# A change to a kernel

A Trainium2 kernel in raw Bass. Each change is traced through the code before it is run; then its result is given, and at the end why.

## The inputs

From the reference program:

~~~python
D_MODEL = 1024
BATCH = 1
SEQ = 256
DEPTH = 2
A_HEADS = 8
A_HEAD_DIM = 64
A_ROT_DIM = A_HEAD_DIM // 4
A_WIDTH = A_HEADS * A_HEAD_DIM
MOBA_BLOCK = 256
MOBA_TOPK = 3
MOBA_Q_CHUNK = 16
B_HEADS = 8
B_NOPE_DIM = 64
B_ROPE_DIM = 32
B_QK_DIM = B_NOPE_DIM + B_ROPE_DIM
B_V_DIM = 64
B_WIDTH = B_HEADS * B_V_DIM
B_Q_RANK = 384
B_KV_RANK = 256
ATTN_Q_BLOCK = 128
ROPE_THETA = 500000.0
N_BRANCH = 2
EPS = 1e-6
NEG = -1e30
D_FF = 2816
N_EXPERTS = 8
EXPERT_TOPK = 2
N_DENSE = (DEPTH + 1) // 2
N_MOE = DEPTH // 2
IN_SPLITS = (A_WIDTH, A_WIDTH, A_WIDTH, B_Q_RANK, B_KV_RANK, B_ROPE_DIM, N_BRANCH * D_MODEL)
IN_WIDTH = sum(IN_SPLITS)
SPLIT_IDX = tuple(int(v) for v in np.cumsum(IN_SPLITS)[:-1])
kernel_name = "hybrid_moba_mla_gated_moe_block"
_drawn_inputs = setup_inputs
def setup_inputs(seed: int = 0) -> dict:
    key = jax.random.key(seed)
    ks = jax.random.split(key, 24)
    f32 = jnp.float32
    def w(k, shape, fan_in):
        return jax.random.normal(k, shape, f32) * (fan_in ** -0.5)
    def g(k, shape):
        return 1.0 + 0.1 * jax.random.normal(k, shape, f32)
    return {
        "x": jax.random.normal(ks[0], (BATCH, SEQ, D_MODEL), f32),
        "attn_norm": g(ks[1], (DEPTH, D_MODEL)),
        "w_in": w(ks[2], (DEPTH, D_MODEL, IN_WIDTH), D_MODEL),
        "moba_q_norm": g(ks[3], (DEPTH, A_HEAD_DIM)),
        "moba_k_norm": g(ks[4], (DEPTH, A_HEAD_DIM)),
        "mla_cq_norm": g(ks[5], (DEPTH, B_Q_RANK)),
        "w_uq": w(ks[6], (DEPTH, B_Q_RANK, B_HEADS * B_QK_DIM), B_Q_RANK),
        "mla_ckv_norm": g(ks[7], (DEPTH, B_KV_RANK)),
        "w_ukv": w(ks[8], (DEPTH, B_KV_RANK, B_HEADS * (B_NOPE_DIM + B_V_DIM)), B_KV_RANK),
        "mla_q_norm": g(ks[9], (DEPTH, B_QK_DIM)),
        "mla_k_norm": g(ks[10], (DEPTH, B_QK_DIM)),
        "w_branch_a": w(ks[11], (DEPTH, A_WIDTH, D_MODEL), A_WIDTH),
        "w_branch_b": w(ks[12], (DEPTH, B_WIDTH, D_MODEL), B_WIDTH),
        "w_out": w(ks[13], (DEPTH, D_MODEL, D_MODEL), D_MODEL),
        "ffn_norm": g(ks[14], (DEPTH, D_MODEL)),
        "dense_w_gate_up": w(ks[15], (N_DENSE, D_MODEL, 2 * D_FF), D_MODEL),
        "dense_w_down": w(ks[16], (N_DENSE, D_FF, D_MODEL), D_FF),
        "router_w": w(ks[17], (N_MOE, D_MODEL, N_EXPERTS), D_MODEL),
        "expert_w_gate_up": w(ks[18], (N_MOE, N_EXPERTS, D_MODEL, 2 * D_FF), D_MODEL),
        "expert_w_down": w(ks[19], (N_MOE, N_EXPERTS, D_FF, D_MODEL), D_FF),
    }
def setup_inputs(seed=0):
    import zlib
    import numpy as np
    out = dict(_drawn_inputs(seed))
    spreads = {}
    factors = {}
    for name, (base, spread) in spreads.items():
        noise = np.random.default_rng([zlib.crc32(name.encode()), seed]).standard_normal(out[name].shape)
        drawn = base * np.exp(spread * noise) if base else spread * noise
        out[name] = __import__('jax').numpy.asarray(drawn.astype(out[name].dtype))
    for name, factor in factors.items():
        out[name] = (out[name] * factor).astype(out[name].dtype)
    return out
~~~

## The kernel

This version passes the check below. Parts that the changes do not touch are left out, as marked.

~~~python
import math
from contextlib import ExitStack
import numpy as np
import concourse.bass as bass
from concourse import mybir
F32 = mybir.dt.float32
F32R = mybir.dt.float32r
I32 = mybir.dt.int32
BF16 = mybir.dt.bfloat16
ALU = mybir.AluOpType
ACT = mybir.ActivationFunctionType
AX_X = mybir.AxisListType.X
P = 128
D = 1024
T = 256
NT = T // P
DT = D // P
DEPTH = 2
EPS = 1e-6
NEG = -1e30
THETA = 500000.0
HEADS = 8
A_DIM, A_ROT = 64, 16
B_NOPE, B_ROT, B_V = 64, 32, 64
B_DIM = B_NOPE + B_ROT
WIDTH = HEADS * A_DIM
Q_RANK, KV_RANK = 384, 256
LOW = Q_RANK + KV_RANK + B_ROT
OFF_Q, OFF_K, OFF_V, OFF_LOW = 0, WIDTH, 2 * WIDTH, 3 * WIDTH
OFF_GATE = OFF_LOW + LOW
DFF = 2816
NEXP, TOPK = 8, 2
CAP = 96
PASSES = -(-T // CAP)
ITEMS = NEXP * PASSES
FF_W = (512, 512, 512, 512, 512, 256)
FF_AT = (0, 512, 1024, 1536, 2048, 2560)
FF = len(FF_W)
BLOCKS = tuple(w // P for w in FF_W)
BESIDE = ((0, 2), (2, 4), (4, DT))
UNIT = 2048
SPLIT = 4
RAW = 3
# ... lines 44 to 49 stand in the diff
GROUPS = CAP // STRIP
GROUPS_OF = (3, 2, 3, 3, 2, 3, 3, 2)
G_BEFORE = tuple(sum(GROUPS_OF[:i]) for i in range(NEXP + 1))
LATE_LESS = G_BEFORE[NEXP] - GROUPS * NEXP
LEAST = STRIP * min(GROUPS_OF)
SLOT0 = (0, LEAST, T - CAP)
WIDE = [i for i in range(1, NEXP) if GROUPS_OF[i] == GROUPS]
RANK_OF = {i: r for r, i in enumerate(WIDE + [i for i in range(1, NEXP) if i not in WIDE])}
assert GROUPS_OF[0] == GROUPS and LEAST == CAP - STRIP and SLOT0[1] + CAP >= SLOT0[2]
KT_E = D // P
PIECES = 2
PIECE = DFF // STRIPS // PIECES
KT_D = PIECE // STRIP
SPREAD_AT = 4
QUARTER = D // STRIPS
E_UNIT = STRIPS * 2 * PIECE
E_BLOCKS = E_UNIT // QUARTER
DN_UNITS = KT_D * STRIPS // E_BLOCKS
PER_ITEM = PIECES * (KT_E + DN_UNITS)
SLOTS = 12
assert KT_D * STRIP == PIECE and E_BLOCKS * DN_UNITS == KT_D * STRIPS
def gu_no(i, c, b):
    return KT_E * c + b if i == 0 else PER_ITEM * i + 12 * c + b - DN_UNITS
def dn_no(i, c, u):
    if c:
        return PER_ITEM * (i + 1) + u + (KT_E - DN_UNITS if i < NEXP - 1 else -DN_UNITS)
    return PER_ITEM * i + 2 * KT_E + u
def packed_experts(gate_up, down):
    e = gate_up.shape[0]
    g = gate_up.reshape(e, STRIPS, KT_E, STRIP, 2, STRIPS, PIECES, PIECE).transpose(0, 6, 2, 1, 3, 5, 4, 7)
    d = down.reshape(e, STRIPS, PIECES, KT_D, STRIP, STRIPS, QUARTER).transpose(0, 2, 3, 5, 1, 4, 6)
    d = d.reshape(e, PIECES, DN_UNITS, E_BLOCKS, P, QUARTER).transpose(0, 1, 2, 4, 3, 5)
    return np.ascontiguousarray(np.concatenate([g.reshape(e, -1, P, E_UNIT), d.reshape(e, -1, P, E_UNIT)], 1))
def ordinary(i):
    return isinstance(i, int) and i < NEXP
def groups_of(i):
    return GROUPS_OF[i] if ordinary(i) else GROUPS
def groups_before(i):
    return G_BEFORE[i] if ordinary(i) else i * GROUPS + LATE_LESS
def y_place(i, g):
    last = groups_of(i) - 1
    return (7, 0) if g == last else (6, g * QUARTER)
def stage_no(i, c, g):
    if ordinary(i):
        return 2 * G_BEFORE[i] + GROUPS_OF[i] * c + g + 1
    return i * (2 * GROUPS) + (2 * LATE_LESS + GROUPS * c + g + 1)
def stage_ahead(i, c, g):
    if c:
        return stage_no(i, 0, g)
    if ordinary(i):
        return stage_no(i - 1, 1, min(g, GROUPS_OF[i - 1] - 1))
    return i * (2 * GROUPS) + 2 * LATE_LESS
def scores_at(k):
    n = k + AHEAD
    if n < HEADS:
        return (n, n + 1) if n % 2 == 0 else ()
    return (n,) if n < 2 * HEADS else ()
MERGES = ((0, 0), (1, 0), (0, 1), (1, 1))
def pieces(j):
    return {FF - 2: [(0, 2), (2, 3), (3, 4)], FF - 1: [(0, 1), (1, 2)]}.get(j, [(0, 2), (2, 4)])
def up_pieces(j):
    return 3 if j == FF - 1 else 4
def mixer_units(l):
    return ([("low", l, w, 2 * LOW) for w in range(4)]
            + [(name, l, h, UNIT) for name in "qkv" for h in range(2)]
            + [("uq", l, half, 3 * HEADS * B_DIM // 2) for half in range(2)] + [("ukv", l, 0, UNIT)]
            + [("g", l, j, UNIT) for j in range(8)]
            + [("br" + "ab"[b], l, c, UNIT) for c in range(2) for b in range(2)]
            + [("wo", l, w, UNIT) for w in range(4)])
def dense_units():
    units = [("gu", 0, p, 4 * FF_W[0]) for p in range(4)]
    for j in range(1, FF + 1):
        if j < FF - 1:
            units += [("gu", j, p, 4 * FF_W[j]) for p in range(4)]
        if j == FF - 1:
            units += [("gu", j, p, (hi - lo) * 2 * FF_W[j]) for p, (lo, hi) in enumerate(BESIDE)]
        units += [("dn", j - 1, p, (hi - lo) * D) for p, (lo, hi) in enumerate(pieces(j - 1))]
    return units
UNITS = mixer_units(0) + dense_units() + mixer_units(1)
U = {key[:3]: u for u, key in enumerate(UNITS)}
SIZE = [key[3] for key in UNITS]
NU = len(UNITS)
def late_no(i, at, more=0):
    return i * PER_ITEM + (at + more)
def landed(n):
# ... lines 135 to 170 left out
class Tile:
    def __init__(self, bank, fill, free, done):
        self.bank, self.fill, self.free, self.done = bank, fill, free, done
# ... lines 174 to 176 left out
    def use(self, bank, evacs=1, fills=1):
# ... lines 178 to 184 left out
def trunk(nc, a, out, h_rows):
    banks = Banks(8)
    tile = {}
    def plan_mixer(l):
# ... lines 189 to 201 left out
        for half in range(2):
# ... lines 203 to 209 left out
        for t in range(NT):
            for half in range(2):
                tile["ukv", l, t, half] = banks.use(4 + 2 * t + half, 2)
# ... lines 213 to 222 left out
        for half in range(2):
# ... lines 224 to 226 left out
        for t, half in MERGES:
# ... lines 228 to 236 left out
        for half in range(2):
# ... lines 238 to 246 left out
    LAST = {"low": lambda l, n: n == 3 and ("ckv", l, 1), "q": lambda l, n: n == 1 and ("q", l, 1),
            "k": lambda l, n: n == 1 and ("k", l, 1), "v": lambda l, n: n == 1 and ("v", l, 1),
            "uq": lambda l, n: ("uq", l, 1, n), "ukv": lambda l, n: ("ukv", l, 1, 1), "g": lambda l, n: n % 2 == 1 and ("gate", l, n // 2, 1),
# ... lines 250 to 256 left out
    with ExitStack() as ctx:
# ... lines 258 to 313 left out
        sq = [mix[:, o_gate + w * NT * HEADS * B_DIM:o_gate + (w + 1) * NT * HEADS * B_DIM] for w in range(2)]
# ... lines 315 to 320 left out
        qk_b = mix[:, o_qkb:o_qkb + 2 * NT * HEADS * B_DIM].rearrange("p (w t c) -> p w t c", w=2, t=NT)
# ... lines 322 to 392 left out
        drained = [sem(f"bank{b}_drained") for b in range(8)]
# ... lines 394 to 412 left out
        kr_placed = sem("kr_placed")
        gains_turned = sem("gains_turned")
        sq_ready = sem("sq_ready")
        sq_used = sem("sq_used")
# ... lines 417 to 492 left out
        def _(sp):
# ... lines 494 to 501 left out
            def source(kind, x0, x1):
# ... lines 503 to 510 left out
                if kind == "ukv":
# ... lines 512 to 553 left out
            def first_free(n):
                if n == 0:
                    filled_("yT", DEPTH - 1, 1, 1)
                elif n == 1:
# ... lines 558 to 560 left out
                elif n in (2, 3):
                    sp.wait_ge(split, NU + n - 3)
                elif n == 4:
                    t_ = tile["mT", DEPTH - 1, 1, 1]
                    sp.wait_ge(drained[t_.bank], t_.done)
                    sp.dma_start(g_row, a["ffn_norm"][DEPTH - 1].partition_broadcast(P)).then_inc(g_row_in, 16)
                elif n == 6:
                    sp.wait_ge(used, used_count[U["wo", DEPTH - 1, 1]])
                elif n == 9:
# ... lines 570 to 605 left out
            for half in range(2):
                cols = slice(half * 512, (half + 1) * 512)
# ... lines 608 to 611 left out
        def _(pe):
            def fill(t):
                pe.wait_ge(drained[t.bank], t.free)
# ... lines 615 to 617 left out
            def evacuated(t):
                pe.wait_ge(drained[t.bank], t.done)
# ... lines 620 to 647 left out
            def mixer(l):
                for t in range(NT):
# ... lines 650 to 652 left out
                    for w in range(4):
# ... lines 654 to 658 left out
                        for kk in range(2):
                            if t == 0 and u == 0:
                                pe.wait_ge((first_split, split)[kk], 1)
                            for t_, lo, hi in ((cq, 0, Q_RANK), (ckv, Q_RANK, LOW)):
                                last = three(ps[t_.bank][:, 0:hi - lo], own(hT, 2 * w + kk, t), u,
                                             slice(kk * LOW + lo, kk * LOW + hi), w + kk == 0, w == 3 and kk == 1)
# ... lines 665 to 670 left out
                def project(name):
                    for half in range(2):
                        u = U[name, l, half]
                        ready(u)
                        for t in range(NT):
# ... lines 676 to 678 left out
                            for kk in range(4):
                                last = three(ps[t_.bank][:, :], own(hT, 4 * half + kk, t), u, slice(kk * WIDTH, (kk + 1) * WIDTH),
# ... lines 681 to 700 left out
                for half in range(2):
                    u = U["uq", l, half]
                    ready(u)
                    for t in range(NT):
                        t_ = tile["uq", l, t, half]
                        start(t_)
                        for r in range(3):
                            last = three(ps[t_.bank][:, 0:n], own(lowT, r, t), u, slice(r * n, (r + 1) * n), r == 0, r == 2)
# ... lines 709 to 743 left out
                def gates(k):
# ... lines 745 to 751 left out
                    for kk in range(4):
                        kt = 4 * part_kt + kk
                        last = three(ps[t_.bank][:, :], own(hT, kt, t), u, slice(kk * 512, (kk + 1) * 512), kt == 0, kt == DT - 1)
                    if part_kt:
                        last.then_inc(filled[t_.bank], 1)
                    elif t:
                        done_with(last, u)
                def turn_b(hd):
# ... lines 760 to 762 left out
                    for w in range(2):
                        for t in range(NT):
                            last = pe.transpose(ps[t_.bank][0:B_DIM, (2 * w + t) * P:(2 * w + t + 1) * P],
                                                qk_b[:, w, t, hd * B_DIM:(hd + 1) * B_DIM], ident)
                    last.then_inc(filled[t_.bank], 1)
                def values(k):
# ... lines 769 to 777 left out
                    if k == HEADS + 1:
                        for t in range(NT):
                            for half in range(2):
                                evacuated(tile["ukv", l, t, half])
                    def of(hd):
                        rows_ = slice(hd % 2 * A_DIM, (hd % 2 + 1) * A_DIM)
# ... lines 784 to 796 left out
                def branch(half, t, b):
# ... lines 798 to 805 left out
                    for kt in range(4):
                        last = three(ps[t_.bank][:, :], own(yT, 4 * b + kt, t), u, slice(kt * 512, (kt + 1) * 512), kt == 0, kt == 3)
# ... lines 808 to 815 left out
                def kv_up(t):
                    u = U["ukv", l, 0]
                    for half in range(2):
                        t_ = tile["ukv", l, t, half]
                        start(t_)
                        for r in range(2):
                            at = r * D + half * 512
                            last = three(ps[t_.bank][:, :], own(lowT, 3 + r, t), u, slice(at, at + 512), r == 0, r == 1)
                        last.then_inc(filled[t_.bank], 1)
                evacuated(tile["lowT", l, 2])
                ready(U["ukv", l, 0])
# ... lines 827 to 848 left out
                def project_out(t, w, halves):
# ... lines 850 to 852 left out
                    for kk in range(2):
# ... lines 854 to 856 left out
                        for half in halves:
# ... lines 858 to 861 left out
                            last = three(ps[t_.bank][:, :], own(merged, kt, t), u, slice(at, at + 512), kt == 0, kt == DT - 1)
# ... lines 863 to 891 left out
            def dense():
                def gate_up(j, p, t):
                    u, w = U["gu", j, p], FF_W[j]
                    if j == FF - 1:
                        lo, hi = BESIDE[p]
                        for kt in range(lo, hi):
                            last = three(ps[t][:, :], own(hT, kt, t), u, slice((kt - lo) * 2 * w, (kt - lo + 1) * 2 * w),
                                         kt == 0, kt == DT - 1)
                        return last
                    for kk in range(4):
                        kt = 4 * (p % 2) + kk
                        last = three(ps[2 * (p // 2) + t][:, 0:w], own(hT, kt, t), u, slice(kk * w, (kk + 1) * w),
# ... lines 904 to 912 left out
                def down(j, p, t, half, b):
                    lo = pieces(j)[p][0]
                    at = (b - lo) * D + half * 512
                    return three(ps[4 + 2 * t + half][:, :], own(d_hidT[j % 2], b, t), U["dn", j, p], slice(at, at + 512),
# ... lines 917 to 967 left out
            def routing():
# ... lines 969 to 999 left out
                for t in range(NT):
                    cols = slice(8 * t, 8 * t + 8)
# ... lines 1002 to 1006 left out
            def strip(q):
                return slice(STRIP * q, STRIP * (q + 1))
# ... lines 1009 to 1033 left out
            def gather_first():
                for b in range(4, 8):
                    pe.wait_ge(drained[b], bank_done[b])
# ... lines 1037 to 1045 left out
            def gate_up_e(i, c):
                first = isinstance(i, int) and i + c == 0
                for b in range(KT_E):
# ... lines 1049 to 1051 left out
                    for g in range(groups_of(i)):
# ... lines 1053 to 1055 left out
                        elif b == 0:
# ... lines 1057 to 1149 left out
            for b in range(4):
                pe.wait_ge(drained[b], bank_done[b])
# ... lines 1152 to 1174 left out
        def _(act):
# ... lines 1176 to 1182 left out
            act.activation(ss_h[:, 0, :], half_neg[:, :], ACT.Square)
            def copy_out(dst, t_, src):
                act.copy(dst, src).then_inc(drained[t_.bank], 1)
            def scaled_out(dst, t_, src, t):
                act.mul(dst, src, rs_x[:, t:t + 1]).then_inc(drained[t_.bank], 1)
            def hi(u):
                act.wait_ge(raw_in[u % RAW], LANDED[u])
                if u >= SPLIT:
                    act.wait_ge(*unit_use(u - SPLIT))
                act.copy(w_hi[u % SPLIT][:, 0:SIZE[u]], raw[u % RAW][:, 0:SIZE[u]]).then_inc(hi_ready, 1)
            def square(n, t):
                if n == 0:
                    act.wait_ge(x_in[t], 16)
                for half in range(2) if n else ():
                    t_ = tile["dense", t, half] if n == 2 else tile["wo", n // 2, t, half]
                    act.wait_ge(drained[t_.bank], t_.done)
                act.activation(h[:, t, :], x[:, t, :], ACT.Square, scale=1.0 / 32, accum_out=ms_x[:, t:t + 1]).then_inc(norm_sq, 1)
# ... lines 1200 to 1207 left out
            def low_out(l, t):
                act.wait_ge(norm_rstd, 4 * l + t + 1)
                for name, j, n, at in (("cq", 0, Q_RANK, 0), ("ckv", 1, KV_RANK, Q_RANK)):
                    t_ = tile[name, l, t]
                    full(t_)
                    c = 2 * t + j
                    act.activation(mix[:, o_gate + c * Q_RANK:o_gate + c * Q_RANK + n], ps[t_.bank][:, 0:n], ACT.Square,
                                   scale=rs_x[:, t:t + 1], accum_out=ss_low[:, c:c + 1]).then_inc(low_sq, 1)
                    m = n if name == "cq" else LOW - Q_RANK
                    scaled_out(low[:, t, at:at + m], t_, ps[t_.bank][:, 0:m], t)
            def mixer(l):
                u0 = U["low", l, 0]
                low_out(l, 0)
                hi(u0 + 4)
                hi(u0 + 5)
                hi(u0 + 6)
                low_out(l, 1)
                hi(u0 + 7)
                act.wait_ge(low_sq, 4 * (l + 1))
                for w, name in enumerate("qk"):
                    hi(u0 + 8 + 2 * w)
                    for t in range(NT):
                        t_ = tile[name, l, t]
                        full(t_)
                        last = act.activation(sq[w][:, t * WIDTH:(t + 1) * WIDTH], ps[t_.bank][:, :], ACT.Square,
                                              scale=rs_x[:, t:t + 1])
                        if t == NT - 1:
                            last.then_inc(sq_ready, 1)
                        scaled_out(qk_a[:, w, t, :], t_, ps[t_.bank][:, :], t)
                    hi(u0 + 9 + 2 * w)
                for j, rs in enumerate(((0, 1), (2,), (3, 4))):
                    t_ = tile["lowT", l, j]
                    full(t_)
                    for n, r in enumerate(rs):
                        g = gain(l, "cq", r) if r < 3 else gain(l, "ckv", r - 3)
                        act.mul(lowT[0][:, r, :], ps[t_.bank][:, n * T:(n + 1) * T], g).then_inc(lowT_hi_set, 1)
                hi(u0 + 12)
                hi(u0 + 13)
                for t in range(NT):
                    t_ = tile["v", l, t]
                    full(t_)
                    scaled_out(v[:, 0, t, :], t_, ps[t_.bank][:, :], t)
                def exponentials(k):
                    act.wait_ge(max_ready, 16 * l + k + 1)
                    b, hd = k // HEADS, k % HEADS
                    for t, (lo, hi_) in enumerate(((0, P), (P, 3 * P))):
                        last = act.activation(pr[:, k % 2, lo:hi_], sc[:, k % 2, lo:hi_], ACT.Exp,
                                              scale=rs_h[:, 2 * b, t * HEADS + hd:t * HEADS + hd + 1], bias=neg_max[:, k % 2, t:t + 1], accum_out=row_sum[:, b, t, hd:hd + 1])
                    last.then_inc(exp_done, 1)
                act.wait_ge(sq_used, 4 * l + 1)
                n = HEADS * B_DIM // 2
                for half in range(2):
                    for t in range(NT):
                        t_ = tile["uq", l, t, half]
                        full(t_)
                        at = (2 * t + half) * n
                        last = act.activation(sq[0][:, at:at + n], ps[t_.bank][:, 0:n], ACT.Square)
                        if t + half == 2:
                            last.then_inc(sq_ready, 1)
                        copy_out(qk_b[:, 0, t, half * n:(half + 1) * n], t_, ps[t_.bank][:, 0:n])
                    if half == 0:
                        hi(u0 + 14)
                for hp in range(4):
                    t_ = tile["aT", l, hp]
                    full(t_)
                    copy_out(qkT_a[:, hp, :], t_, ps[t_.bank][:, :])
                hi(u0 + 15)
                def kv_out(t):
                    for half in range(2):
                        t_ = tile["ukv", l, t, half]
                        full(t_)
                        src = ps[t_.bank][:, :].rearrange("p (h c) -> p h c", h=4)
                        dst = qk_b[:, 1, t, half * n:(half + 1) * n].rearrange("p (h c) -> p h c", h=4)
                        copy_out(dst[:, :, 0:B_NOPE], t_, src[:, :, 0:B_NOPE])
                        copy_out(v[:, 1, t, half * 4 * B_V:(half + 1) * 4 * B_V].rearrange("p (h c) -> p h c", h=4), t_,
                                 src[:, :, B_NOPE:])
                def scale_probs(k):
                    act.wait_ge(inv_ready, len(ON_ACT) * l + ON_ACT.index(k) + 1)
                    b, hd = k // HEADS, k % HEADS
                    for t, (lo, hi_) in enumerate(((0, P), (P, 3 * P))):
                        p_ = pr[:, k % 2, lo:hi_]
                        last = act.mul(p_, p_, row_inv[:, b, t, hd:hd + 1])
                    last.then_inc(probs_scaled, 1)
                kv_out(0)
                exponentials(0)
                scale_probs(0)
                exponentials(1)
                kv_out(1)
                scale_probs(1)
                def k_squares():
                    act.wait_ge(kr_placed, l + 1)
                    for t in range(NT):
                        for half in range(2):
                            t_ = tile["ukv", l, t, half]
                            act.wait_ge(drained[t_.bank], t_.done)
                    act.wait_ge(sq_used, 4 * l + 2)
                    for t in range(NT):
                        last = act.activation(sq[1][:, t * 2 * n:(t + 1) * 2 * n], qk_b[:, 1, t, :], ACT.Square)
                    last.then_inc(sq_ready, 1)
                def gate_out(c, t):
                    if c == 0:
                        act.wait_ge(sq_used, 4 * l + 4)
                    t_ = tile["gate", l, c, t]
                    full(t_)
                    scaled_out(gate[:, t, c * 512:(c + 1) * 512], t_, ps[t_.bank][:, :], t)
                for k in range(16):
                    if 0 < k < 15:
                        exponentials(k + 1)
                    t_ = tile["pT", l, k]
                    full(t_)
                    if k >= 2:
                        used_values(l, k - 2)
                    copy_out(pT[:, k % 2, :], t_, ps[t_.bank][:, 0:3 * P])
                    if k and k + 1 in ON_ACT:
                        scale_probs(k + 1)
                    if k % 4 == 3:
                        gate_out(k // 4, 0)
                    if k and k % 4 == 0:
                        gate_out(k // 4 - 1, 1)
                    if k in B_TURNS:
                        hd = k - B_TURNS[0]
                        t_ = tile["bT", l, hd]
                        full(t_)
# ... lines 1331 to 1341 stand in the diff
                    for t in range(NT):
                        t_ = tile["gate", l, c, t]
                        act.wait_ge(drained[t_.bank], t_.done)
                by_half = gate.rearrange("p t (b h c) -> p t h b c", b=2, h=2)
                for n, (t, half) in enumerate(MERGES):
                    part_ = by_half[:, t, half, :, :]
                    act.activation(part_, part_, ACT.Sigmoid).then_inc(gate_ready, 1)
                    if n == 1:
                        hi(u0 + 25)
                hi(u0 + 26)
                for n, (t, half) in enumerate(MERGES):
                    if n > 1:
                        hi(u0 + 25 + n)
                    t_ = tile["mT", l, t, half]
                    full(t_)
                    act.copy(merged[0][:, 4 * half:4 * half + 4, t * P:(t + 1) * P], view(t_.bank, 4, P)).then_inc(merged_hi_set, 1)
            def used_values(l, k):
                if k % 4 > 1:
                    t_ = tile["yT", l, k // 8, k // 4 % 2]
                    act.wait_ge(filled[t_.bank], t_.fill)
                else:
                    act.wait_ge(pv_done, 4 * l + k // 4 + 1)
            def turned_y(l, quad):
                b, j = quad // 2, quad % 2
                t_ = tile["yT", l, b, j]
                full(t_)
                act.copy(yT[0][:, 4 * b + 2 * j:4 * b + 2 * j + 2, :], view(t_.bank, 2, T)).then_inc(yT_hi_set, 1)
            def dense():
                def silu(j, t):
                    act.wait_ge(*unit_use(U["gu", j, 2 if j == FF - 1 else 1]))
                    if j:
                        act.wait_ge(d_hid_done, 2 * j)
                    else:
                        act.wait_ge(norm_rstd, 2 + t + 1)
                    act.activation(d_act[:, t, 0:FF_W[j]], ps[t][:, 0:FF_W[j]], ACT.Silu, scale=rs_x[:, t:t + 1]).then_inc(d_silu, 1)
                def turned_high(j):
                    for t in range(NT):
                        act.wait_ge(d_turn, 2 * j + t + 1)
                        act.copy(d_hidT[j % 2][0][:, 0:BLOCKS[j], t * P:(t + 1) * P],
                                 view((4 if j == 0 else 2) + t, BLOCKS[j], P)).then_inc(d_turned_hi, 1)
                for u in range(U["gu", 0, 0], U["dn", FF - 1, 0]):
                    kind, j, p, _ = UNITS[u]
                    if kind == "gu" and p == (2 if j == FF - 1 else 1):
                        if j == 1:
                            turned_high(0)
                        for t in range(NT):
                            silu(j, t)
                    hi(u + SPLIT)
                    if kind == "dn" and p == 0:
                        turned_high(j + 1)
            def turned_x(t):
                t_ = tile["xT", t, 0]
                full(t_)
                copy_out(xT[:, 0:4, t * P:(t + 1) * P], t_, view(t_.bank, 4, P))
            act.wait_ge(gcol_set, 1)
            hT_high(0, 0, (0,))
            act.wait_ge(raw_in[0], LANDED[0])
            act.copy(w_hi[0][:, 0:LOW], raw[0][:, 0:LOW]).then_inc(first_hi_ready, 1)
            act.copy(w_hi[0][:, LOW:2 * LOW], raw[0][:, LOW:2 * LOW]).then_inc(hi_ready, 1)
            hi(1)
            hT_high(0, 0, (1,))
            hi(2)
            hi(3)
            hT_high(0, 1)
            square(0, 0)
            square(0, 1)
            mixer(0)
            square(1, 0)
            hi(29)
            hi(30)
            hT_high(1, 0)
            hi(31)
            hi(32)
            hT_high(1, 1)
            square(1, 1)
            dense()
            hT_high(2, 0)
            hi(67)
            square(2, 0)
            hi(68)
# ... lines 1422 to 1441 left out
            def silu_e(i, c):
                n = groups_of(i) - 1
                ahead = 2 * (G_BEFORE[i] - i) if ordinary(i) else i * (2 * GROUPS - 2) + 2 * LATE_LESS
                for g in range(groups_of(i)):
                    if g < n:
                        act.wait_ge(gu_done, ahead + (n * c + g + 1))
                    elif isinstance(i, int):
# ... lines 1449 to 1454 left out
            def results(i):
                act.wait_ge(meta_now, i + 1)
                n = groups_of(i)
                for g in range(n):
                    if g < n - 1:
                        act.wait_ge(y_done, i + 1)
                    elif isinstance(i, int):
# ... lines 1462 to 1487 left out
        def _(dve):
# ... lines 1489 to 1500 left out
            def hT_low(n, t, halves=range(2)):
                for g in halves:
                    t_ = tile["hT", n, t, g]
                    dve.wait_ge(hT_hi_set, 16 * n + 8 * t + 4 * g + 4)
                    for m in range(4):
                        kt = 4 * g + m
                        cols = slice(t * P, (t + 1) * P)
                        dve.scalar_tensor_tensor(
                            out=hT_lo[:, kt, cols], in0=ps[t_.bank][:, m * P:(m + 1) * P], scalar=gain(*NORM_GAIN[n], kt),
                            in1=hT_hi[:, kt, cols].bitcast(F32), op0=ALU.mult, op1=ALU.subtract).then_inc(drained[t_.bank], 1)
            def head_pieces(l, w):
                branch_b = w >= 2
                buf = (qk_b if branch_b else qk_a)[:, w % 2, :, :]
# ... lines 1514 to 1540 left out
                    step(dve.tensor_tensor(x12, x12, tmp, ALU.add))
                    dve.sem_inc(qk_normed, 1)
                return [scale] * (w % 2) + [gains] * (w != 2) + [cross, straight, total]
            def mixer(l):
                u0 = U["low", l, 0]
                lo(u0 + 4)
                lo(u0 + 5)
                lo(u0 + 6)
                lo(u0 + 7)
                dve.wait_ge(low_rstd, l + 1)
                dve.wait_ge(norm_rstd, 4 * l + NT)
                for t in range(NT):
                    for j, (lo_, hi) in enumerate(((0, Q_RANK), (Q_RANK, Q_RANK + KV_RANK))):
                        t_ = tile[("cq", "ckv")[j], l, t]
                        dve.wait_ge(drained[t_.bank], t_.done)
                        dve.tensor_scalar(low[:, t, lo_:hi], low[:, t, lo_:hi], rs_low[:, 2 * t + j:2 * t + j + 1], None,
                                          ALU.mult).then_inc(low_scaled, 1)
                def sum_squares(w):
                    dve.wait_ge(sq_ready, 4 * l + w + 1)
                    dim = B_DIM if w >= 2 else A_DIM
                    dve.reduce_sum(ss_h[:, w, :], sq[w % 2][:, 0:NT * HEADS * dim].rearrange("p (h c) -> p h c", c=dim),
                                   AX_X).then_inc(sq_used, 1)
                def heads_a(w):
                    for t in range(NT):
                        t_ = tile["qk"[w], l, t]
                        dve.wait_ge(drained[t_.bank], t_.done)
                    for piece in head_pieces(l, w):
                        piece()
                def softmax_max(k):
                    t_ = tile["s", l, k]
                    full(t_)
                    if k >= 2:
                        dve.wait_ge(exp_done, 16 * l + k - 1)
                    ins = dve.tensor_tensor(sc[:, k % 2, :], ps[t_.bank][:, 0:3 * P], con("mask"), ALU.add)
                    ins.then_inc(drained[t_.bank], 1)
                    dve.wait_ge(drained[t_.bank], t_.done)
                    dve.reduce_max(row_max[:, k % 2, 0:1], sc[:, k % 2, 0:P], AX_X)
                    step(dve.reduce_max(row_max[:, k % 2, 1:2], sc[:, k % 2, P:3 * P], AX_X))
                    if k % HEADS == 0:
                        dve.wait_ge(head_rstd, 4 * l + 2 * (k // HEADS) + 1)
                    rs_q = rs_h[:, 2 * (k // HEADS), :].rearrange("p (t c) -> p t c", t=NT)[:, :, k % HEADS]
                    dve.scalar_tensor_tensor(out=neg_max[:, k % 2, :], in0=row_max[:, k % 2, :], scalar=-1.0, in1=rs_q,
                                             op0=ALU.mult, op1=ALU.mult).then_inc(max_ready, 1)
                lo(u0 + 8)
                if l == 0:
                    dve.wait_ge(const_in, 16)
                    dve.wait_ge(heads_in, 16 * 4)
                    dve.wait_ge(router_in, 16)
                    dve.wait_ge(gcol_set, 2)
                    ffn = gcol[:, DEPTH * G0["ffn"] + DT:DEPTH * G0["ffn"] + 2 * DT]
                    dve.tensor_tensor(router[:, :, :], router[:, :, :], ffn.unsqueeze(2).broadcast_to([P, DT, NEXP]),
                                      ALU.mult).then_inc(router_set, 1)
                sum_squares(0)
                lo(u0 + 9)
                dve.wait_ge(gains_turned, l + 1)
                heads_a(0)
                lo(u0 + 10)
                sum_squares(1)
                lo(u0 + 11)
                for j, rs in enumerate(((0, 1), (2,), (3, 4))):
                    t_ = tile["lowT", l, j]
                    dve.wait_ge(lowT_hi_set, 5 * l + rs[-1] + 1)
                    for n, r in enumerate(rs):
                        g = gain(l, "cq", r) if r < 3 else gain(l, "ckv", r - 3)
                        dve.scalar_tensor_tensor(out=lowT[1][:, r, :], in0=ps[t_.bank][:, n * T:(n + 1) * T], scalar=g,
                                                 in1=lowT[0][:, r, :].bitcast(F32), op0=ALU.mult, op1=ALU.subtract).then_inc(
                            drained[t_.bank], 1)
                lo(u0 + 12)
                heads_a(1)
                lo(u0 + 13)
                sum_squares(2)
                lo(u0 + 14)
                def invert(k):
                    dve.wait_ge(exp_done, 16 * l + k + 1)
                    b, hd = k // HEADS, k % HEADS
                    return dve.reciprocal(row_inv[:, b, :, hd], row_sum[:, b, :, hd])
                def invert_for_act(k):
                    invert(k).then_inc(inv_ready, 1)
                for k in range(AHEAD):
                    softmax_max(k)
                invert_for_act(0)
                lo(u0 + 15)
                invert_for_act(1)
                for t in range(NT):
                    for half in range(2):
                        t_ = tile["uq", l, t, half]
                        dve.wait_ge(drained[t_.bank], t_.done)
                def yT_low(quad):
                    b, j = quad // 2, quad % 2
                    t_ = tile["yT", l, b, j]
                    dve.wait_ge(yT_hi_set, 4 * l + quad + 1)
                    ms = slice(4 * b + 2 * j, 4 * b + 2 * j + 2)
                    dve.tensor_tensor(yT[1][:, ms, :], view(t_.bank, 2, T), yT[0][:, ms, :].bitcast(F32),
                                      ALU.subtract).then_inc(drained[t_.bank], 1)
                pieces_b = head_pieces(l, 2) + head_pieces(l, 3)
                splits = {5: 16, 7: 17, 9: 18, 11: 19, 12: 20, 14: 21, 15: 22}
                maxima = {2: (2, 3), 3: (4, 5)}
                for k in range(AHEAD, 16):
                    if k > 7:
                        invert_for_act(k - 1)
                    for n in maxima.get(k, (k,) if k > 7 else ()):
                        softmax_max(n)
                    if k in (2, 3):
                        invert_for_act((2, 4)[k - 2])
                    for n, piece in enumerate(pieces_b[B_PIECES[k]]):
                        piece()
                        if (k, n) in ((2, 1), (4, 0)):
                            invert_for_act((3, 5)[(k - 2) // 2])
                    if k == 2:
                        sum_squares(3)
                    if k == 5:
                        softmax_max(6)
                        softmax_max(7)
                    if k in splits:
                        lo(u0 + splits[k])
                    if k >= 6 and (k - 6) % 4 == 0:
                        yT_low((k - 6) // 4)
                    if k == 6:
                        invert_for_act(6)
                invert_for_act(15)
                lo(u0 + 23)
                yT_low(3)
                lo(u0 + 24)
                def times_gate(t, half, b):
                    t_ = tile["br", l, half, t, b]
                    full(t_)
                    cols = slice(b * D + half * 512, b * D + (half + 1) * 512)
                    dve.tensor_tensor(prod[:, t, b, :], ps[t_.bank][:, :], gate[:, t, cols], ALU.mult).then_inc(drained[t_.bank], 1)
                def merge(t, half):
                    dve.wait_ge(gate_ready, 4 * l + MERGES.index((t, half)) + 1)
                    for b in range(2):
                        times_gate(t, half, b)
                    for b in range(2):
                        t_ = tile["br", l, half, t, b]
                        dve.wait_ge(drained[t_.bank], t_.done)
                    dve.tensor_tensor(prod[:, t, 0, :], prod[:, t, 0, :], prod[:, t, 1, :], ALU.add).then_inc(merged_sum, 1)
                def merged_low(t, half):
                    t_ = tile["mT", l, t, half]
                    dve.wait_ge(merged_hi_set, 4 * l + MERGES.index((t, half)) + 1)
                    parts = [part_[:, 4 * half:4 * half + 4, t * P:(t + 1) * P] for part_ in merged]
                    dve.tensor_tensor(parts[1], view(t_.bank, 4, P), parts[0].bitcast(F32), ALU.subtract).then_inc(drained[t_.bank], 1)
                merge(0, 0)
                merge(1, 0)
                lo(u0 + 25)
                merged_low(0, 0)
                merge(0, 1)
                merged_low(1, 0)
                lo(u0 + 26)
                merge(1, 1)
                lo(u0 + 27)
                merged_low(0, 1)
                lo(u0 + 28)
                merged_low(1, 1)
            def add_to_x(t, *key, halves=range(2)):
                for half in halves:
                    t_ = tile[(*key, t, half)]
                    if key[0] == "dense":
                        dve.wait_ge(d_y, 2 * t + half + 1)
                    else:
                        full(t_)
                    xs = x[:, t, half * 512:(half + 1) * 512]
                    dve.tensor_tensor(xs, xs, ps[t_.bank][:, :], ALU.add).then_inc(drained[t_.bank], 1)
            def dense():
                def hidden(j, t):
                    dve.wait_ge(d_silu, 2 * j + t + 1)
                    dve.wait_ge(*unit_use(U["gu", j, up_pieces(j) - 1]))
                    w = FF_W[j]
                    ups = ps[t][:, w:2 * w] if j == FF - 1 else ps[2 + t][:, 0:w]
                    dve.scalar_tensor_tensor(out=d_hid[:, t, 0:w], in0=ups, scalar=rs_x[:, t:t + 1],
                                             in1=d_act[:, t, 0:w], op0=ALU.mult, op1=ALU.mult).then_inc(d_hid_done, 1)
                def turned_low(j):
                    for t in range(NT):
                        dve.wait_ge(d_turned_hi, 2 * j + t + 1)
                        cols = slice(t * P, (t + 1) * P)
                        parts = [part_[:, 0:BLOCKS[j], cols] for part_ in d_hidT[j % 2]]
                        dve.tensor_tensor(parts[1], view((4 if j == 0 else 2) + t, BLOCKS[j], P), parts[0].bitcast(F32),
                                          ALU.subtract).then_inc(d_turned, 1)
                for u in range(U["gu", 0, 0], U["dn", FF - 1, 0]):
                    kind, j, p, _ = UNITS[u]
                    if kind == "gu" and p == up_pieces(j) - 1:
                        for t in range(NT):
                            hidden(j, t)
                    if kind == "gu" and p == 1 and j == 1:
                        turned_low(0)
                    if u == U["dn", FF - 1, 0] - 1:
                        add_to_x(0, "dense", halves=(0,))
                    lo(u + SPLIT)
                    if kind == "dn" and p == 0:
                        turned_low(j + 1)
            def turned_x(t):
                t_ = tile["xT", t, 1]
                full(t_)
                dve.tensor_copy(xT[:, 4:8, t * P:(t + 1) * P], view(t_.bank, 4, P)).then_inc(drained[t_.bank], 1)
# ... lines 1734 to 1742 left out
            for part_, ready_, done in ((slice(0, LOW), first_hi_ready, first_split), (slice(LOW, 2 * LOW), hi_ready, split)):
                dve.wait_ge(ready_, 1)
                dve.tensor_tensor(w_lo[0][:, part_], raw[0][:, part_], w_hi[0][:, part_].bitcast(F32), ALU.subtract).then_inc(done, 1)
# ... lines 1746 to 1800 left out
            dve.tensor_tensor(sign, sign, view(r_.bank, NT, NEXP), ALU.mult).then_inc(drained[r_.bank], 1)
# ... lines 1802 to 1804 left out
            dve.wait_ge(drained[r_.bank], r_.done)
# ... lines 1806 to 1810 left out
            dve.tensor_copy(counts, ps[n_.bank][:, 0:NEXP]).then_inc(drained[n_.bank], 1)
            dve.tensor_tensor(lg, raw_lg, rs_x.unsqueeze(2).broadcast_to([P, NT, NEXP]), ALU.mult).then_inc(drained[t_.bank], 1)
            dve.wait_ge(drained[t_.bank], t_.done)
            step(dve.reduce_max(r2[0], lg, AX_X))
            dve.tensor_tensor(lg, lg, r2[0].unsqueeze(2).broadcast_to([P, NT, NEXP]), ALU.subtract).then_inc(route_ready, 1)
            dve.wait_ge(drained[n_.bank], n_.done)
# ... lines 1817 to 1966 left out
        def _(pool):
            pool.memset(half_neg[:, :], -0.5).then_inc(half_set, 1)
            pool.wait_ge(half_set, 1)
            def rstd(dst, src, parts, ms_sem, n, done, times=1):
# ... lines 1971 to 1975 left out
                pool.tensor_tensor(dst[:, 0:w], dst[:, 0:w], half_neg[:, 0:w], ALU.pow).then_inc(done, 1)
# ... lines 1977 to 1995 left out
            for l in range(DEPTH):
# ... lines 1997 to 2005 left out
                for w in range(4):
                    if w == 2:
                        for t in range(NT):
                            t_ = tile["ckv", l, t]
                            pool.wait_ge(drained[t_.bank], t_.done)
                        for t in range(NT):
                            dst = qk_b[:, 1, t, :].rearrange("p (h c) -> p h c", c=B_DIM)[:, :, B_NOPE:]
                            src = low[:, t, Q_RANK + KV_RANK:LOW].unsqueeze(1).broadcast_to([P, HEADS, B_ROT])
                            last = pool.tensor_copy(dst, src)
                        last.then_inc(kr_placed, 1)
                    pool.wait_ge(sq_used, 4 * l + w + 1)
# ... lines 2017 to 2056 left out
~~~

## The check

Each version is built for the chip and then run in the instruction-level simulator with its race detector on. The run must end, and the outputs must be finite and agree with the reference within bounds. A version can fail by a data race, a semaphore race, a deadlock, NaN or inf, wrong values, a read of memory that it has not written, or a refusal by the build. The simulator fills memory that was never written with NaN and refuses most reads of bytes that still belong to an earlier tile.

## Change 1, to the kernel above

~~~diff
--- before.py
+++ after.py
@@ -44,6 +44,7 @@
 AHEAD = 2
 ON_ACT = tuple(range(16))
 B_TURNS = range(4, 12)
+HIGHS = {1: 16, 5: 17, 6: 18, 8: 19, 10: 20, 12: 21, 14: 22}
 B_PIECES = {k: slice((0, 3, 6)[k - 2], (3, 6, 8)[k - 2]) if k < 5 else slice(0) for k in range(2, 16)}
 STRIPS = 4
 STRIP = P // STRIPS
@@ -1331,11 +1332,12 @@
                         copy_out(qkT_b[0:B_DIM, hd, :], t_, ps[t_.bank][0:B_DIM, :])
                     if k == 1:
                         k_squares()
-                    if k % 2:
-                        hi(u0 + 16 + k // 2)
+                    if k in HIGHS:
+                        hi(u0 + HIGHS[k])
                     if k and k % 4 == 0:
                         turned_y(l, k // 4 - 1)
                 gate_out(3, 1)
+                hi(u0 + 23)
                 hi(u0 + 24)
                 turned_y(l, 3)
                 for c in range(4):
~~~

### Trace

1. The diff, hunk by hunk.
 - Hunk 1 adds `HIGHS`, mapping an ACT loop trip k to a unit offset: 1:16, 5:17, 6:18, 8:19, 10:20, 12:21, 14:22.
 - Hunk 2 replaces `hi(u0 + 16 + k // 2)` on odd k with `hi(u0 + HIGHS[k])`. It touches `w_hi[u % 4]`, `raw[u % 3]`, `raw_in`, `hi_ready` and the unit-use waits.
 - It also adds `hi(u0 + 23)` after `gate_out(3, 1)`, before `hi(u0 + 24)`.

2. Is any unit lost, doubled or reordered? The old trips k=1,3,...,15 gave 16,17,...,23. The new ones give 16..22 in the loop, then 23, then 24. The sequence of ACT copies is identical, so every `hi_ready` count still names the same unit. No operand is new. This closes.

3. Does `hi` meet an unmet unit-use wait at its new place? From `mixer_units`, low is 0..3, q 4..5, k 6..7, v 8..9, uq 10..11, ukv 12 and g 13..20. `hi(17)` needs unit 13, used by gate 0. ACT has taken gate 0 out by k=4, before k=5. `hi(18)` at k=6 needs unit 14, also gate 0. `hi(19)` at k=8 needs unit 15, and `gate_out(1, 1)` stands earlier in that trip. `hi(22)` at k=14 needs unit 18, of gate 2, whose last output leaves at k=12. These close.

4. Does any gate need its weights before the moved copy? `gate_out(2, 0)` at k=11 needs units 17 and 18, copied at 5 and 6. `gate_out(3, 0)` at k=15 needs 19 and 20, copied at 8 and 10. Their low parts come in DVE trips 7, 9, 11 and 12. The high copies stand early enough for this.

5. The partner is DVE: `splits = {5: 16, 7: 17, 9: 18, 11: 19, 12: 20, 14: 21, 15: 22}` calls `lo(u0 + splits[k])`. The body of `lo` is left out. The printed unit 0 form waits on `ready_` (`first_hi_ready` or `hi_ready`) and then computes `raw - w_hi`, so the low part needs the ACT copy of its unit.

6. How far may ACT's copy lag? In ACT trip k, `scale_probs(k + 1)` stands before `hi`, and `ON_ACT` is all of `range(16)`. It waits for `inv_ready` at `16 * l + k + 2`. For k+1 of 7 or more, DVE issues `invert_for_act(k + 1)` at the head of trip k+2, after trip k+1's `lo`; for 15 it stands after the loop. The Trainium skill describes the VectorE and ScalarE queues as strict FIFO, so a blocked wait holds what follows it. A `lo` in DVE trip m therefore needs its `hi` in ACT trip m-2 or earlier.

7. First trips. `lo(16)` in DVE 5 has its `hi` in ACT 1. `lo(17)` in DVE 7 has its `hi` in ACT 5. ACT 5's `scale_probs(6)` is met by `invert_for_act(6)` at the end of DVE 6, before `lo(17)`. Both close.

8. Middle trips. `lo(18)`: DVE 9, ACT 6, limit 7. `lo(19)`: DVE 11, ACT 8, limit 9. `lo(20)`: DVE 12, ACT 10, limit 10. `lo(21)`: DVE 14, ACT 12, limit 12. All hold, the last two with no slack.

9. Last trip. `lo(22)`: DVE 15, ACT 14, limit 13. Does a cycle really form? ACT 14 runs `exponentials(15)`, the pT copy, `scale_probs(15)`, and only then `hi(u0 + 22)`. With l=0, `scale_probs(15)` waits for `inv_ready` 16.

10. Count `inv_ready` up to `lo(22)`: heads 0 and 1 before the loop; 2 and 3 in trip 2; 4 in trip 3; 5 in trip 4; 6 in trip 6; 7..14 in trips 8..15. That is 15. The sixteenth is `invert_for_act(15)`, after the loop and behind `lo(u0 + 22)`. That `lo` needs `hi(22)`, which sits behind ACT's wait for 16. Neither queue can move.

11. Did the earlier order escape? `hi(22)` stood in ACT 13, whose `scale_probs(14)` is met at the head of DVE 15. `hi(23)` stood in ACT 15, and `lo(u0 + 23)` follows `invert_for_act(15)`. So the count agrees with a passing version, and the cycle belongs to the move from 13 to 14.

12. The new `hi(23)` needs unit 19, spent by gate 3 before `gate_out(3, 1)` can finish; its raw slot needs unit 20's split, from DVE 12. It adds no fault of its own.

13. Weighing: the ACT 14 and DVE 15 cycle depends on no timing and is met in layer 0, before any output is written. The forecast is a deadlock, with ACT on `inv_ready` and DVE on unit 22's high part. It rests on the left-out `lo` waiting as its unit 0 form does.

Verdict before the run: it deadlocks (chance of passing: 3 in 100).

### Result

The version deadlocked.

~~~text
DeadlockException: Deadlock detected!
simulate(): machine quiescent with 24 timeline(s) still parked — deadlock:
  core 0 I-11484: parked on SemWait { wait: SyncWait { sync_type: semaphore, id: 155, ant_name: Some("inv_ready"), wait_mode: sem_ge_imm, wait_value: Some(16), wait_reg: None }, receive_overhead_ns: 8 }
  core 0 I-12723: parked on SemWait { wait: SyncWait { sync_type: semaphore, id: 103, ant_name: Some("hi_ready"), wait_mode: sem_ge_imm, wait_value: Some(23), wait_reg: None }, receive_overhead_ns: 7 }
  core 0 I-14083: parked on SemWait { wait: SyncWait { sync_type: semaphore, id: 135, ant_name: Some("norm_sq"), wait_mode: sem_ge_imm, wait_value: Some(3), wait_reg: None }, receive_overhead_ns: 35 }
[cut]
~~~

## Trying a fix

Steps 9 and 10 found this cycle: `inv_ready` at 16 is ACT's `scale_probs(15)`; `hi_ready` at 23 is DVE's `lo(u0 + 22)`. The Pool-side `norm_sq` wait at 3 likely follows. The remaining entries are cut. Trip 13 restores step 6's limit for `14: 22`.

~~~diff
--- before.py
+++ after.py
@@ -45,5 +45,5 @@
 ON_ACT = tuple(range(16))
 B_TURNS = range(4, 12)
-HIGHS = {1: 16, 5: 17, 6: 18, 8: 19, 10: 20, 12: 21, 14: 22}
+HIGHS = {1: 16, 5: 17, 6: 18, 8: 19, 10: 20, 12: 21, 13: 22}
 B_PIECES = {k: slice((0, 3, 6)[k - 2], (3, 6, 8)[k - 2]) if k < 5 else slice(0) for k in range(2, 16)}
 STRIPS = 4
~~~

ACT 13 waits only for `invert_for_act(14)`, at the head of DVE 15 and before `lo(u0 + 22)`. Unit 18 is spent before `gate_out(2, 1)` in ACT 12, and unit 19's split, likely what frees the raw slot, comes in DVE 11. Units 20 and 21 keep trips 10 and 12, exactly at the limit. The order of copies stays 16 to 24. The remaining risk is the later `hi(u0 + 23)` behind `gate_out(3, 1)`, whose PE side is partly left out. Chance of passing: 92 in 100.

The patched version passed the check.

The pass confirms that unit 22's copy in trip 13 breaks the cycle; the patched version was not run on a chip. The patch cures the fault and gives up only the change's one-trip delay of that unit. The forecast's "ACT 13 waits only for `invert_for_act(14)`" is false: `exponentials(14)` also waits for `max_ready`, met by `softmax_max(14)` in DVE 14, and the bank waits come on top. Its raw-slot reading was a guess at left-out lines.

## Why change 1 failed

The deciding rule comes from the code's waits plus the Trainium skill's PSUM page, which calls the ScalarE and VectorE queues strict FIFO: a high copy must not stand behind a wait that its partner meets only after needing that copy. Before the change `hi(u0 + 16 + k // 2)` put unit 22 in trip 13, behind `scale_probs(14)`, which the head of VectorE trip 15 meets. A chip would hang too (not run).

The trace in hindsight. Steps 9 and 10 decided it, and they hold: a recount gives the same 15 increments. The limit of ACT trip m-2 in step 6 and the margins of steps 7 and 8 come out as stated. Steps 5 and 13 rested on the left-out body of `lo`; the parked wait on `hi_ready` settles that it does wait for its unit's high copy. The trace named no second fault, and the patched version showed none, though it leaves units 17, 20, 21 and 22 all exactly at the limit; step 7 did not point this out for unit 17.

To carry over. When high-part copies move between trips of one in-order queue, take every wait ahead of each moved copy, not only the nearest, and count whether the partner queue can meet it before its own wait for that copy. Test the last trip separately, where the needed increment may stand after the loop.
